# A change to a kernel

A Trainium2 kernel in Tile. Each change is traced through the code before it is run; then its result is given, and at the end why.

## The inputs

From the reference program:

~~~python
D_MODEL = 1024
BATCH = 1
SEQ = 1024
DEPTH = 1
DEC_BATCH = 1
DEC_SEQ = 64
PAST_LEN = 1024
CHUNK = 64
EPS = 1e-6
NEG_INF = -1e30
RET_HEADS = 4
RET_DK = 256
RET_DV = D_MODEL // RET_HEADS
ROPE_BASE = 10000.0
SWA_HEADS = 16
SWA_KV_HEADS = 2
SWA_GROUP = SWA_HEADS // SWA_KV_HEADS
SWA_HD = 64
WINDOW = 128
WIN_CHUNKS = WINDOW // CHUNK
REL_BUCKETS = 32
REL_MAX_DIST = 128
N_MEM = 256
MEM_HEADS = 4
MEM_HD = D_MODEL // MEM_HEADS
D_FF = -(-(8 * D_MODEL) // (3 * 256)) * 256
SPLIT_SIZES = (RET_HEADS * RET_DK, RET_HEADS * RET_DK, RET_HEADS * RET_DV, RET_HEADS * RET_DV,
               SWA_HEADS * SWA_HD, SWA_KV_HEADS * SWA_HD, SWA_KV_HEADS * SWA_HD, D_MODEL, D_MODEL)
SPLIT_OFFS = tuple(int(o) for o in np.cumsum(SPLIT_SIZES)[:-1])
D_IN = sum(SPLIT_SIZES)
kernel_name = 'hybrid_retention_swa_stream_step'
~~~

The reference program's inputs, by name, type and shape:

~~~text
x_prompt: float32 [1, 1024, 1024]
x_sample: float32 [1, 64, 1024]
cache_ret_state: float32 [1, 1, 4, 256, 256]
cache_swa_k: float32 [1, 1, 128, 2, 64]
cache_swa_v: float32 [1, 1, 128, 2, 64]
cache_mem_k: float32 [1, 1, 256, 4, 256]
cache_mem_v: float32 [1, 1, 256, 4, 256]
mem_prompt: float32 [1, 256, 1024]
rel_bias: float32 [32, 16]
g_attn: float32 [1, 1024]
w_in: float32 [1, 1024, 7424]
w_ret_out: float32 [1, 1024, 1024]
w_swa_out: float32 [1, 1024, 1024]
w_mix_out: float32 [1, 1024, 1024]
swa_sinks: float32 [1, 16]
g_cross: float32 [1, 1024]
g_mem: float32 [1, 1024]
w_cq: float32 [1, 1024, 1024]
w_mk: float32 [1, 1024, 1024]
w_mv: float32 [1, 1024, 1024]
w_co: float32 [1, 1024, 1024]
g_ffn: float32 [1, 1024]
w_gate: float32 [1, 1024, 2816]
w_up: float32 [1, 1024, 2816]
w_down: float32 [1, 2816, 1024]
g_final: float32 [1024]
~~~

## The kernel

This version passes the check below. Parts that the changes do not touch are left out, as marked.

~~~python
import math
from contextlib import ExitStack, contextmanager
import numpy as np
import concourse.bacc as bacc
import concourse.bass as bass
import concourse.tile as tile
from concourse import mybir
from concourse.bass_utils import run_bass_kernel_spmd
F32 = mybir.dt.float32
F32R = mybir.dt.float32r
AF = mybir.ActivationFunctionType
ALU = mybir.AluOpType
# ... lines 13 to 15 left out
P = 128
D = 1024
KT = D // P
SEQ = 1024
SMP = 64
T = SEQ + SMP
CH = ((0, 384), (384, 384), (768, 320))
CQ = ((0, 256), (256, 256), (512, 256), (768, 320))
BLK = 256
# ... lines 25 to 34 left out
HALF = T // 2
HC = HALF // 2
OPS = ("B11", "T1", "T2", "B21", "T3", "B22", "T4", "B12")
def shape_constants():
    f32 = np.float32
    half = 128
# ... lines 41 to 90 left out
class Kernel:
    def __init__(self, nc, tc, io, decay):
        self.nc, self.tc, self.io, self.decay = nc, tc, io, decay
        self.later = []
        self.refill = None
    def load(self, out, in_):
        return self.nc.sync.dma_start(out, in_).ins
    def store(self, out, in_):
        self.nc.sync.dma_start(out, in_)
    def split(self, src, hi, lo):
        self.last_cast = self.nc.scalar.copy(hi, src).ins
        return self.nc.vector.tensor_tensor(out=lo, in0=src, in1=hi.bitcast(F32), op=ALU.subtract).ins
    def unit(self, src, blocks, width=P, room=None):
        return self.unit_parts(self.unit_raw(src, blocks, width, room), blocks, width)
    def unit_raw(self, src, blocks, width=P, room=None):
        raw = room() if room else self.wp.tile([P, 1024], F32, tag="raw", bufs=2, name="raw")
        self.loaded = self.load(raw[:, :blocks * width].rearrange("p (a b) -> p a b", b=width), src)
        return raw
    def unit_parts(self, raw, blocks, width=P):
        parts, per = [], 512 // width
        for a in range(0, blocks, per):
            w = min(per, blocks - a) * width
            q = self.new_op()
            self.split(raw[:, a * width:a * width + w], q[:, 0, :w], q[:, 1, :w])
            parts += [(q[:, 0, i:i + width], q[:, 1, i:i + width]) for i in range(0, w, width)]
        return parts
    def new_op(self):
        return self.wp.tile([P, 2, 512], F32R, tag="wq", bufs=self.wbufs, name="wq")
    def mm3(self, ps, wh, wl, xh, xl, start, stop):
        mm = self.nc.tensor.matmul
        mm(ps, wh, xh, start=start, stop=False)
        mm(ps, wh, xl, start=False, stop=False)
        self.last_mm = mm(ps, wl, xh, start=False, stop=stop).ins
    def dense(self, unit, xs, c0, n):
        ps = self.dense_psum()
        nk = len(xs)
        for k in range(nk):
            self.mm3(ps[:, :n], *unit[k], xs[k][:, 0, c0:c0 + n], xs[k][:, 1, c0:c0 + n], k == 0, k == nk - 1)
# ... lines 129 to 134 left out
    def weight_ops(self, raws, n=512, skip=()):
        nc = self.nc
        half = [[raws[i][:, j * n:(j + 1) * n] for j in range(2)] for i in range(2)]
        (a11, a12), (a21, a22) = half
        add, sub = ALU.add, ALU.subtract
        w = {}
        def put(name, src):
            if name in skip:
                return
            q = w[name] = self.new_op()
            self.split(src, q[:, 0, :n], q[:, 1, :n])
# ... lines 146 to 159 left out
        return self.ps.tile([P, 2, 512], F32, tag="q", name="pq")
    def multiply(self, ps, w, xs, first=True, last=True):
        mm = self.nc.tensor.matmul
        for k, x in enumerate(xs):
            ks = slice(k * P, (k + 1) * P)
            start, stop = first and k == 0, last and k == len(xs) - 1
            for c in range(2):
                cs = slice(c * HC, (c + 1) * HC)
                mm(ps[:, c, :HC], w[:, 0, ks], x[:, 0, cs], start=start, stop=False)
                mm(ps[:, c, :HC], w[:, 0, ks], x[:, 1, cs], start=False, stop=False)
            for c in range(2):
                self.last_mm = mm(ps[:, c, :HC], w[:, 1, ks], x[:, 0, c * HC:(c + 1) * HC], start=False, stop=stop).ins
        return ps[:, :, :HC]
    def product(self, w, x, name, operand):
        ps = self.multiply(self.bank_pair(), w[name], x[operand])
        if self.refill is not None:
            self.refill(operand)
        return ps
    def plain_weights(self, raws, n=512):
        w = {}
        for j in range(2):
            for i in range(2):
                q = w[i, j] = self.new_op()
                self.split(raws[i][:, j * n:(j + 1) * n], q[:, 0, :n], q[:, 1, :n])
        return w
    def plain(self, w, x, emit, early=None):
        ps = {}
# ... lines 187 to 192 left out
        if early is not None:
            with self.tc.issue_after(self.last_mm):
                early()
        out = [part(i, 0, 1) for i in range(2)]
        out.append(part(0, 1, 1))
        with self.tc.issue_after(self.last_mm):
# ... lines 199 to 203 left out
    def strassen(self, w, x, emit, part=False):
# ... lines 205 to 207 left out
        ps = self.product(w, x, "P1", "B11")
        self.run_later()
        nc.scalar.copy(u1, ps)
# ... lines 211 to 213 left out
        ps = self.product(w, x, "P7", "T3")
# ... lines 215 to 218 left out
    def gained(self, dst, c0, n, src, g, k):
        nc = self.nc
        hi, lo = dst[:, 0, c0:c0 + n], dst[:, 1, c0:c0 + n]
        nc.scalar.mul(hi, src, g[:, k:k + 1])
        nc.vector.scalar_tensor_tensor(lo, src, g[:, k:k + 1], hi.bitcast(F32), ALU.mult, ALU.subtract)
    def add_square(self, acc, src, first, pool, n):
        nc = self.nc
        if first:
# ... lines 227 to 231 left out
    def rsqrt(self, out, ps, count, root=None, times=None):
        with self.tc.high_priority():
            self.rsqrt_steps(out, ps, count, root, times)
    def rsqrt_steps(self, out, ps, count, root, times):
# ... lines 236 to 245 left out
        if root is not None:
            nc.vector.tensor_tensor(out=root, in0=v, in1=out, op=ALU.mult)
        if times is not None:
            self.last_step = nc.vector.tensor_tensor(out=out, in0=out, in1=times, op=ALU.mult).ins
    def token_rstd(self, r, squares, spans, count, root=None, times=None):
        ps = self.norm_psum("pt")
        pv = ps[:, :2 * len(spans)].rearrange("p (t two) -> p t two", two=2)
        for i, (a, w) in enumerate(spans):
            for j, sq in enumerate(squares):
# ... lines 255 to 265 left out
    def spread(self, out, r):
# ... lines 267 to 270 left out
        for i, (a, w) in enumerate(spans):
            nc.tensor.matmul(pb[:, a:a + w], r[:, i:i + 1].broadcast_to([P, P]), self.ident, start=True, stop=True)
        nc.scalar.copy(out, pb[:, :n])
    def run(self):
        nc, tc, io = self.nc, self.tc, self.io
        with ExitStack() as ctx:
            cp = ctx.enter_context(tc.tile_pool(name="const", bufs=1, reuse_waits="tile"))
            self.np = ctx.enter_context(tc.tile_pool(name="norm", bufs=1, reuse_waits="tile"))
            dp = ctx.enter_context(tc.tile_pool(name="scratch", bufs=1, reuse_waits="tile", space=DRAM))
# ... lines 280 to 282 left out
            self.load(self.gains, io["g_all"])
# ... lines 284 to 286 left out
            self.root = cp.tile([P, len(CH), 3], F32, name="root")
# ... lines 288 to 296 left out
            self.d_swa = dp.tile([KT, P, T], F32, name="d_swa")
            self.d_gate = [dp.tile([KT, P, T], F32, name=f"d_gate{i}") for i in range(3)]
            self.d_mix = dp.tile([KT, P, T], F32, name="d_mix")
            self.d_h = [dp.tile([KT, P, T], F32, name=f"d_h{i}") for i in range(2)]
            self.d_op = dp.tile([len(OPS), FT // 2, P, HALF], F32, name="d_op")
            self.d_rb = dp.tile([16, 64 * 256], F32, name="d_rb")
            self.d_qkv = dp.tile([3, KT, P, T], F32, name="d_qkv")
            self.d_skv = dp.tile([2, P, T], F32, name="d_skv")
            self.d_sq = dp.tile([NPAIR // 2, P, 17, 2, 64], F32, name="d_sq")
            with ExitStack() as sctx:
                self.rings = [Ring(sctx.enter_context(tc.tile_pool(name=f"ring{i}", bufs=1, reuse_waits="tile", side="right")))
                              for i in range(2)]
                self.mem = sctx.enter_context(ExitStack())
# ... lines 310 to 316 stand in the diff
                rp = sctx.enter_context(tc.tile_pool(name="rf", bufs=1, reuse_waits="tile", side="right"))
                self.rstd_f = rp.tile([P, T], F32, name="rstd_f")
                self.temp = sctx.enter_context(ExitStack())
                self.new_b12(self.temp, side="right")
                self.cross_out_phase()
                self.ffn_phase()
    def weights(self, bufs):
        self.left.close()
        self.wbufs = bufs
        self.wp = self.left.enter_context(self.tc.tile_pool(name="weights", bufs=2, reuse_waits="tile"))
    def sums_pool(self, ctx):
        self.fp = ctx.enter_context(self.tc.tile_pool(name="fa", bufs=1, reuse_waits="tile"))
    @contextmanager
    def plain_psum(self, **where):
        with ExitStack() as ctx:
            pd = ctx.enter_context(self.tc.tile_pool(name="pd", bufs=3, reuse_waits="tile", space=PSUM, **where))
            self.dense_psum = lambda: pd.tile([P, 512], F32, tag="d", name="pd")
            yield
    def new_b12(self, ctx, **where):
        bp = ctx.enter_context(self.tc.tile_pool(name="b12", bufs=1, reuse_waits="tile", **where))
        self.b12 = bp.tile([P, 4, 2, HALF], F32R, name="b12")
    def busy(self, count):
        ps = self.bank_pair()[:, 0, :P]
        for i in range(count):
            self.last_mm = self.nc.tensor.matmul(ps, self.ones, self.ones, start=True, stop=True).ins
    def start_phase(self, ctx):
        nc, tc, io = self.nc, self.tc, self.io
# ... lines 344 to 351 left out
        raws = [self.wp.tile([P, 1024], F32, tag="raw", bufs=2, name="raw") for i in range(2)]
        def columns(j):
            for i in range(2):
                self.load(raws[i][:, j * 512:(j + 1) * 512].rearrange("p (k m) -> p k m", m=P), io["w_v"][i][:, 4 * j:4 * j + 4])
        def pieces(k0, t):
            hs = slice(t * HALF, (t + 1) * HALF)
            for k in range(k0, k0 + 4):
                x = xr()
                self.load(x, io["xT"][k, :, hs])
                nc.scalar.mul(self.xg[k][:, hs], x, g[:, k:k + 1])
        for n, (k0, t) in enumerate(((0, 0), (0, 1), (4, 0), (4, 1))):
            pieces(k0, t)
# ... lines 364 to 367 left out
        self.load(self.ident, io["c_ident"])
# ... lines 369 to 371 left out
    def token_squares(self):
        nc, tags = self.nc, ("kt", "vb", "ss", "st")
        for t in range(2):
            hs = slice(t * HALF, (t + 1) * HALF)
            for k in range(KT):
                x = self.ra.tile([P, HALF], F32, tag=tags[k % 4], bufs=1, name="xsq")
                self.load(x, self.io["xT"][k, :, hs])
# ... lines 379 to 384 left out
        ps = self.norm_psum("pt")
# ... lines 386 to 391 left out
    def spread_roots(self):
        for c0, n in ((0, 512), (512, 512), (1024, SMP)):
# ... lines 394 to 398 left out
            self.nc.scalar.copy(self.rstd[:, c0:c0 + n], pb[:, :n])
    def memory_phase(self, mp):
        nc, tc, io = self.nc, self.tc, self.io
        g_mem = self.gains[:, 4, :]
        mr = self.mem.enter_context(tc.tile_pool(name="mr", bufs=1, reuse_waits="tile", side="right"))
# ... lines 404 to 407 left out
        for k in range(KT):
            x = mp.tile([P, NMEM], F32, tag="mraw", bufs=2, name="mraw")
            self.load(x, io["memT"][:, k, :])
# ... lines 411 to 416 left out
            if k % 2:
                yield
        self.token_rstd(self.mtok, [macc], self.spans(NMEM), D)
        yield
        self.spread(macc, self.mtok)
        for m in range(KT):
            ps = self.dense(self.unit(io["w_mk"][m], KT, room=room), ms, 0, NMEM)
            o = out()
            nc.vector.tensor_tensor(out=o, in0=ps, in1=macc, op=ALU.mult)
            self.store(self.d_mk[m // 2, :, m % 2, :], o)
            self.store(io["o_mk"][m], o)
            yield
        for h in range(H):
            us = [self.unit(io["w_mv"][h, i], 4, 256, room) for i in range(2)]
            if h == H - 1:
                self.first_units = us
                yield
                return
            for t in range(2):
# ... lines 436 to 441 left out
                self.store(self.d_mv[h, :, t, :], o)
                self.store(io["o_mv"][t * P:(t + 1) * P, h * 256:(h + 1) * 256], o)
            yield
    def bias_table(self):
        nc, io = self.nc, self.io
# ... lines 447 to 449 left out
        self.load(table, io["rel_bias"])
        self.load(onehot, io["c_onehot"])
# ... lines 452 to 454 left out
        self.store(self.d_rb.rearrange("h (i c) -> h i c", c=256), rb.unsqueeze(1).broadcast_to([16, 64, 256]))
        row = self.np.tile([1, 16], F32, tag="row", bufs=1, name="row")
        self.load(row, io["sinks"])
        ps = self.norm_psum("ps")
# ... lines 459 to 462 left out
    def project_phase(self):
        nc, tc, io = self.nc, self.tc, self.io
        with ExitStack() as ctx:
# ... lines 466 to 472 left out
            first = self.start_phase(sctx)
            stage = self.early
            count = [0]
            half = lambda t: slice(t * HALF, (t + 1) * HALF)
# ... lines 477 to 480 left out
            def taken(ps, sb):
                o = staged()
                if sb is None:
                    nc.scalar.copy(o, ps)
# ... lines 485 to 487 left out
            def project(w, put, act=None, other=None):
                def emit(i, t, ps, sb):
                    o = taken(ps, sb)
                    (nc.vector if act is not None else nc.gpsimd).tensor_tensor(
                        out=o, in0=o, in1=self.rstd[:, half(t)], op=ALU.mult)
                    if act is not None:
                        nc.scalar.activation(o, o, act)
                    if other is not None:
                        r = op.tile([P, HALF], F32, tag="other", bufs=4, name="other")
                        self.load(r, other(i)[:, half(t)])
                        nc.gpsimd.tensor_tensor(out=o, in0=o, in1=r, op=ALU.mult)
                    put(i, t, o)
                cast = self.last_cast
                self.strassen(w, self.ops, emit)
                return cast
            def rotated(w, h, j):
                done = {}
                def emit(i, t, ps, sb):
# ... lines 506 to 509 left out
                    cos, sin = (rope[:, i, half(t)] for i in range(2))
# ... lines 511 to 516 left out
                    nc.gpsimd.tensor_tensor(out=a, in0=a, in1=sb, op=ALU.subtract)
                    nc.gpsimd.tensor_tensor(out=b, in0=b, in1=sa, op=ALU.add)
                    self.store(self.d_qkv[j, 2 * h, :, half(t)], a)
                    self.store(self.d_qkv[j, 2 * h + 1, :, half(t)], b)
                self.strassen(w, self.ops, emit)
            def values(w, h, by=self.strassen):
                def emit(i, t, ps, sb):
                    self.store(self.d_qkv[2, 2 * h + i, :, half(t)], taken(ps, sb))
                by(w, self.ops, emit)
            pair = lambda w, h: self.load_ops([io[w][2 * h + i] for i in range(2)])
            def queries(p):
                def put(i, t, o):
                    d = self.d_sq[p, :, :, i, :]
                    r = lambda x: x.rearrange("p (c q) -> p c q", q=64)
                    if t == 0:
                        self.store(d[:, 0:8, :], r(o[:, :512]))
                        self.store(d[:, 8, 0:32], o[:, 512:])
                    else:
                        self.store(d[:, 8, 32:64], o[:, :32])
                        self.store(d[:, 9:17, :], r(o[:, 32:]))
                return put
            values(first, 0, self.plain)
            first = pair("w_k", 0)
            sctx.close()
            stage, count = self.stage_tiles(), [0]
            with ExitStack() as rctx:
                self.ra = rctx.enter_context(tc.tile_pool(name="ra", bufs=1, reuse_waits="tile"))
                rope = self.ra.tile([P, 2, T], F32, name="rope")
                for t in range(2):
                    self.load(rope[:, :, half(t)], io["c_rope"][:, :, half(t)])
                for h in range(H):
                    rotated(pair("w_k", h) if h else first, h, 1)
                    if h == 0:
                        self.token_squares()
                    rotated(pair("w_q", h), h, 0)
                    if h == 0:
                        self.token_roots()
                        self.retention_setup()
                    else:
                        values(pair("w_v", h), h)
                    if h:
                        project(pair("w_sq", h - 1), queries(h - 1))
                    self.retention(h)
                    if h == 0:
# ... lines 561 to 566 stand in the diff
            op = ctx.enter_context(tc.tile_pool(name="op", bufs=1, reuse_waits="tile"))
# ... lines 568 to 575 stand in the diff
                    store = nc.gpsimd.dma_start if (idx, m) == (2, KT - 2) else nc.scalar.dma_start if idx else self.store
                    put = lambda i, t, o, idx=idx, m=m, store=store: store(self.d_gate[idx][m + i, :, half(t)], o)
                    other = None if idx else lambda i, m=m: self.d_ret[m + i]
                    with tc.issue_after(project(pair(w, m // 2), put, act, other)):
                        for i in range(steps.pop(0)):
                            if (idx, m, i) == (0, 6, 0):
                                with tc.issue_after(self.last_mm):
                                    next(memory)
                            else:
                                next(memory)
            next(memory)
            self.begin_swa()
    def retention_setup(self):
        nc, tab = self.nc, self.tab
        self.load(tab[:, 0], self.io["c_kdec"])
        self.load(tab[:, 1], self.io["c_gdec"])
# ... lines 592 to 608 left out
    def retention(self, h):
        nc, io = self.nc, self.io
# ... lines 611 to 613 left out
        self.load(dm, io["c_dmask"][h])
# ... lines 615 to 617 left out
        pair = lambda tag: ra.tile([P, 2, 2, BLK], F32R, tag=tag, bufs=1, name=tag)
# ... lines 619 to 622 left out
        for b in range(NBLK):
            c0 = b * BLK
            ks, qs, vf = pair("ks"), aside("qs"), new("vf")
            kraw, qraw = ks[:, 1].bitcast(F32), qs[:, 1].bitcast(F32)
            self.load(kraw, src(1, c0, BLK))
            self.load(vf, src(2, c0, BLK))
            self.load(qraw, src(0, c0, BLK))
            pk = self.turned(kraw, BLK)
            kt = pair("kt")
            for jt in range(2):
                kd = self.tok[:, 0, h, 2 * b + jt:2 * b + jt + 1]
                nc.scalar.mul(kt[:, 0, jt, :], pk[:, jt, :], kd)
                nc.vector.scalar_tensor_tensor(kt[:, 1, jt, :], pk[:, jt, :], kd, kt[:, 0, jt, :].bitcast(F32),
                                               ALU.mult, ALU.subtract)
            self.split(kraw, ks[:, 0], ks[:, 1])
            self.split(qraw, qs[:, 0], qs[:, 1])
            pv = self.turned(vf, BLK)
            vb = aside("vb")
            for jt in range(2):
                r = self.rtok[:, 2 * b + jt:2 * b + jt + 1]
                nc.scalar.mul(vb[:, 0, jt, :], pv[:, jt, :], r)
                nc.vector.scalar_tensor_tensor(vb[:, 1, jt, :], pv[:, jt, :], r, vb[:, 0, jt, :].bitcast(F32),
                                               ALU.mult, ALU.subtract)
            pss = self.bank("pss")
            for jt in range(2):
                js = slice(jt * P, (jt + 1) * P)
                for dt in range(2):
                    self.mm3(pss[:, jt, :], ks[:, 0, dt, js], ks[:, 1, dt, js], qs[:, 0, dt, :], qs[:, 1, dt, :],
# ... lines 651 to 653 left out
            for jt, first, a, n in ((0, 0, 0, BLK), (1, P, BLK, BLK - P)):
                nc.vector.scalar_tensor_tensor(sf[:, a:a + n], pss[:, jt, first:], self.rtok[:, 2 * b + jt:2 * b + jt + 1],
                                               dm[:, a:a + n], ALU.mult, ALU.mult)
            self.split(sf, ss[:, 0], ss[:, 1])
# ... lines 658 to 663 left out
            if b == 0:
                state = new("state")
                nc.scalar.copy(state, pkv)
# ... lines 667 to 669 left out
            for it in range(2):
# ... lines 671 to 674 left out
                if b > 0:
                    ts = slice(it * P, (it + 1) * P)
                    for dt in range(2):
                        self.mm3(po[:, it, :], qs[:, 0, dt, ts], qs[:, 1, dt, ts], st[:, 0, dt, :], st[:, 1, dt, :],
                                 False, dt == 1)
            if b < NBLK - 1:
                st = pair("st")
                self.split(state, st[:, 0], st[:, 1])
            self.ret_out(h, po, 2 * b, c0, BLK)
        self.store(io["o_rsp"][h].rearrange("(t p) e -> p t e", p=P), state)
# ... lines 685 to 687 left out
        self.load(s0, io["cstate"][h].rearrange("(t p) e -> p t e", p=P))
        vf = vf[:, :, :SMP]
        for j, x in ((1, kf), (2, vf), (0, qf)):
            self.load(x, src(j, SEQ, SMP))
# ... lines 692 to 709 left out
        self.store(io["o_rss"][h].rearrange("(t p) e -> p t e", p=P), s0)
        self.ret_out(h, po, 8, SEQ, SMP)
    def ret_out(self, h, po, t0, c0, n):
# ... lines 713 to 719 left out
        nc.scalar.copy(o[:w, :nt], po[:w, :nt])
# ... lines 721 to 731 left out
        self.store(self.d_ret[2 * h:2 * h + 2, :, c0:c0 + n].rearrange("t p c -> p t c"), turned[:, :, :n])
    def load_raws(self, srcs):
        raws = []
        for src in srcs:
            raw = self.wp.tile([P, 1024], F32, tag="raw", bufs=2, name="raw")
            self.load(raw.rearrange("p (k m) -> p k m", m=P), src)
            raws.append(raw)
        return raws
    def load_ops(self, srcs):
        return self.weight_ops(self.load_raws(srcs))
# ... lines 742 to 744 left out
    def mix_phase(self):
        with ExitStack() as ctx:
            filler = []
            def fill():
                pieces = self.filler()
                yield []
                yield [pieces] * 6
                count, steps, done = 48 - 10, 2 * 17, 0
                for i in range(steps):
                    goal = count * (i + 1) // steps
                    yield [pieces] * (goal - done)
                    done = goal
                yield [pieces] * 8
            self.swa(ctx, fill())
        self.merge_swa()
    def in_order(self, emit):
        with self.tc.issue_after(self.last_mm):
            return emit()
    def pieces(self, unit, xs, c0, n):
        ps = self.dense_psum()
        nk = len(xs)
        for k in range(nk):
            x = xs[k][:, :, c0:c0 + n]
            self.mm3(ps[:, :n], *unit[k], x[:, 0], x[:, 1], k == 0, k == nk - 1)
            if k == nk // 2 - 1:
                yield
        yield ps[:, :n]
    def swa(self, ctx, fill):
        nc, tc, io = self.nc, self.tc, self.io
        if True:
# ... lines 775 to 780 left out
            def keep():
                for src, o in ((kT, "o_sk"), (vT, "o_sv")):
                    self.store(io[o][0], src[:, SEQ - P:SEQ])
                    self.store(io[o][1], src[:, SEQ + SMP:KC])
            vtok = {}
            def values(lo):
                if lo not in vtok:
                    n = min(P, KC - lo)
                    pt = self.dense_psum()
                    self.last_mm = nc.tensor.transpose(pt[:n, :P], vT[:, lo:lo + n], self.ident).ins
                    vt = vtok[lo] = vts.pop(0)
                    nc.scalar.copy(vt[:n, :], pt[:n, :P])
                return vtok[lo]
            rows = [slice(v * 64, v * 64 + 64) for v in range(2)]
            units = [(v, i) for v in range(2) for i in range(2)]
            halves = [(c, hf) for c in range(17) for hf in range(2)]
# ... lines 797 to 801 left out
            def scores(c, hf):
                ks, j0, nk = keys(c)
# ... lines 804 to 807 left out
                for i in range(2):
                    for v in range(2):
                        self.last_mm = mm(pss[:, v, i * NKEY:i * NKEY + nk], qT[rows[v], 2 * hf + i, c % 4, :],
                                          kT[rows[v], ks:ks + nk], start=True, stop=True).ins
# ... lines 812 to 830 left out
                for v, i in units:
                    nc.scalar.activation(t[:, v, i, :nk], t[:, v, i, :nk], AF.Exp, bias=nm[:, v, i:i + 1],
                                         accum_out=den[:, v, i:i + 1])
                self.marks.append((ready, nc.scalar.activation(es, es, AF.Exp).ins))
# ... lines 835 to 840 left out
            def turn(c, hf):
                ks, j0, nk = keys(c)
                if hf == 0:
                    live[c] = [values(ks + k0) for k0 in range(0, nk, P)]
                t, vt = live.pop((c, hf)), live[c]
                parts = []
                for k0 in range(0, nk, P):
                    n = min(P, nk - k0)
                    pp = pw.tile([P, 512], F32, tag=f"pt{len(parts)}", name="pp")
                    for j, (v, i) in enumerate(units):
                        self.last_mm = nc.tensor.transpose(pp[:n, j * P:(j + 1) * P], t[:, v, i, k0:k0 + n], self.ident).ins
                    pT = sw.tile([P, 512], F32, tag=f"pT{len(parts)}", bufs=2, name="pT")
                    if len(parts) == 0:
                        nc.scalar.copy(pT[:n, :], pp[:n, :])
                    else:
                        nc.vector.tensor_copy(pT[:n, :], pp[:n, :])
                    parts.append((vt[k0 // P], pT, n))
                live[c, hf] = parts
            def weigh(c, hf):
                parts = live.pop((c, hf))
# ... lines 861 to 863 left out
                for j, (val, pT, n) in enumerate(parts):
# ... lines 865 to 873 left out
                if c % 2 == 1 or c == 16:
                    n = 128 if c % 2 == 1 else 64
                    c0 = (c // 2) * P
                    self.store(self.d_swa[:, :, c0:c0 + n].rearrange("m p c -> p m c"),
                               osb.rearrange("p m a q -> p m (a q)")[:, :, :n])
            n = len(halves)
            for i in range(-2, n):
                if i > 0:
                    self.in_order(lambda: weigh(*halves[i - 1]))
                if i + 2 < n:
                    self.in_order(lambda: scores(*halves[i + 2]))
                if i >= 0:
                    self.in_order(lambda: turn(*halves[i]))
                for pieces in next(fill):
                    self.in_order(lambda: next(pieces, None))
                if i == -2:
                    with tc.high_priority(), tc.issue_after(self.last_operand):
                        self.tokens(vT, 1, "cvT")
                if i == 2:
                    with tc.issue_after(self.last_operand):
                        self.load_queries(qTs, 4)
                if i == 8:
                    with tc.issue_after(self.last_operand):
                        keep()
            self.in_order(lambda: weigh(*halves[n - 1]))
            for pieces in next(fill):
                self.in_order(lambda: next(pieces, None))
    def begin_swa(self):
        tc, flat = self.tc, [t.rearrange("p a b -> p (a b)") for t in self.ring_tiles(0, KT, "swin", F32)]
        self.flat, self.kT = flat, flat[0][:, :KC]
        self.bias = flat[2][:, :NPAIR * NKEY].rearrange("p (a b) -> p a b", b=NKEY)
        self.qTs = [t[:, :16 * 2 * 64].rearrange("p (i c e) -> p i c e", i=4, c=4) for t in (flat[1], flat[7])]
        self.lds = [t[:, i * 384:(i + 1) * 384] for t in (flat[3], flat[6]) for i in range(5)]
        with tc.high_priority():
            self.tokens(self.kT, 0, "ckT")
            self.load_queries(self.qTs, 0)
            for e in range(2):
                src = self.d_rb.rearrange("(p e) c -> e c p", e=2)[e, 63:63 + 64 * 255, :]
                src = src.rearrange("(i c) p -> i p c", c=255)[:, :, :NKEY]
# ... lines 913 to 919 stand in the diff
        self.load(dst[:, SEQ + P:], self.d_skv[i, :, SEQ:])
# ... lines 921 to 940 stand in the diff
        self.load(qTs[c // 4 % 2][:, :, :nq, :].rearrange("p i c e -> p i (c e)"), src)
    def ring_tiles(self, i, n, what, dt=F32R):
        return [self.rings[i].tile(f"{what}{k}", dt) for k in range(n)]
    def m_major(self, units, chunks, tail=3, lead=0):
        n = len(units)
        groups = [range(lead)] if lead else []
        groups += [range(m, m + 1) for m in range(lead, n - tail)] + [range(n - tail, n)]
        for ms in groups:
            us = [units[m]() for m in ms]
            for c in chunks:
                for m, u in zip(ms, us):
                    yield m, u, c
    def filler(self):
# ... lines 954 to 959 stand in the diff
                for k in range(KT):
                    x = self.ms[k][:, :, t * P:(t + 1) * P]
                    self.mm3(ps[:, :256], x[:, 0], x[:, 1], *us[k // 4][k % 4], k == 0, k == KT - 1)
                    if k == 3:
                        yield
                o = ld()[:, :256]
                with tc.high_priority():
                    self.values_out = nc.scalar.mul(o, ps[:, :256], self.mtok[:, t:t + 1]).ins
# ... lines 968 to 987 stand in the diff
            bp = ctx.enter_context(tc.tile_pool(name="bq", bufs=2, reuse_waits="tile"))
            pn = ctx.enter_context(tc.tile_pool(name="pnb", bufs=1, reuse_waits="tile", space=PSUM))
            self.norm_psum = lambda name: pn.tile([P, 512], F32, tag="n", name=name)
            ld = lambda: bp.tile([P, 384], F32, tag="ld", bufs=8, name="ld")
            unit = lambda w: [lambda m=m: self.unit(io[w][m], KT) for m in range(KT)]
            swas = self.ring_tiles(0, KT, "swa")
            for c0, n in CH:
                for k in range(KT):
                    a = ld()
                    self.load(a[:, :n], self.d_swa[k, :, c0:c0 + n])
                    self.split(a[:, :n], swas[k][:, 0, c0:c0 + n], swas[k][:, 1, c0:c0 + n])
            mixs = self.ring_tiles(1, KT, "mix")
            for m, u, (c0, n) in self.m_major(unit("w_swa_out"), CH, lead=2):
                g, a = ld(), ld()
                self.load(g[:, :n], self.d_gate[2][m, :, c0:c0 + n])
                self.load(a[:, :n], self.d_mix[m, :, c0:c0 + n])
# ... lines 1004 to 1006 left out
                self.split(a[:, :n], mixs[m][:, 0, c0:c0 + n], mixs[m][:, 1, c0:c0 + n])
            self.xs = self.ring_tiles(0, KT, "xc")
            for m, u, (c0, n) in self.m_major(unit("w_mix_out"), CH):
                x = ld()
                self.load(x[:, :n], io["xT"][m, :, c0:c0 + n])
# ... lines 1012 to 1014 left out
                self.store(self.d_h[0][m, :, c0:c0 + n], x)
# ... lines 1016 to 1018 left out
                if m == KT - 1:
                    root = self.root[:, c0 // 384, :]
                    self.later.append(lambda acc=acc, root=root: self.to_rstd(acc, acc, root=root))
    def cross_phase(self):
        nc, tc, io = self.nc, self.tc, self.io
        mm = nc.tensor.matmul
        with ExitStack() as ctx:
            cp = ctx.enter_context(tc.tile_pool(name="cp", bufs=1, reuse_waits="tile"))
# ... lines 1027 to 1030 left out
            def small_softmax(ps, rows, units, p):
                nm = cp.tile([P, 2], F32, tag="nm", bufs=2, name="cnm")
                den = cp.tile([P, 2], F32, tag="den", bufs=2, name="cden")
                nc.vector.tensor_reduce(nm[:rows, :units], ps[:rows, :units, :], AX.X, ALU.max)
                nc.vector.tensor_scalar(nm[:rows, :units], nm[:rows, :units], -1.0 / 16, None, ALU.mult)
                for i in range(units):
                    nc.scalar.activation(p[:rows, i, :], ps[:rows, i, :], AF.Exp, bias=nm[:rows, i:i + 1], scale=1.0 / 16,
                                         accum_out=den[:rows, i:i + 1])
                nc.vector.reciprocal(den[:rows, :units], den[:rows, :units])
                for i in range(units):
                    nc.vector.tensor_scalar(p[:rows, i, :], p[:rows, i, :], den[:rows, i:i + 1], None, ALU.mult)
            def attend(h):
                us = [self.unit(io["w_cq"][2 * h + i], KT) for i in range(2)]
                hl = []
                for src in (self.d_mk, self.d_mv):
                    raw = t2("mraw")
                    self.load(raw, src[h])
                    s = cp.tile([P, 2, 2, 256], F32R, tag=f"m{len(hl)}", bufs=1, name="mkv")
                    self.split(raw, s[:, 0], s[:, 1])
                    hl.append(s)
                mk, mv = hl
                outs[h] = self.ring_tiles(1, 2, "co")
                for c0, n in CQ:
# ... lines 1054 to 1057 left out
                    qs = cp.tile([P, 2, 2, 256], F32R, tag="qs", bufs=2, name="cqs")
                    self.split(qf, qs[:, 0], qs[:, 1])
# ... lines 1060 to 1064 left out
                    for t in range(2):
                        for dt in range(2):
                            q = qs[:, :, dt, t * P:(t + 1) * P]
# ... lines 1068 to 1075 left out
                    self.split(pt, pT[:, 0], pT[:, 1])
# ... lines 1077 to 1082 left out
                    for dt in range(2):
                        o = outs[h][dt]
                        self.split(po[:, dt, :], o[:, 0, c0:c0 + 256], o[:, 1, c0:c0 + 256])
                ck, cv = t2("ck"), t2("cv")
                self.load(ck, io["cmkT"][h])
                self.load(cv, io["cmv"][h])
# ... lines 1089 to 1102 left out
                for dt in range(2):
                    o = outs[h][dt]
                    self.split(po[:, dt, :SMP], o[:, 0, SEQ:T], o[:, 1, SEQ:T])
# ... lines 1106 to 1108 left out
    def cross_out_phase(self):
        nc, tc, io = self.nc, self.tc, self.io
        with ExitStack() as ctx:
            cq = ctx.enter_context(tc.tile_pool(name="cq", bufs=1, reuse_waits="tile"))
            ctx.enter_context(self.plain_psum(side="right"))
            pn = ctx.enter_context(tc.tile_pool(name="pnc", bufs=1, reuse_waits="tile", space=PSUM, side="right"))
# ... lines 1115 to 1118 left out
            units = [lambda m=m: self.unit(io["w_co"][m], KT) for m in range(KT)]
            norms, rs = [], []
            for m, u, (c0, n) in self.m_major(units, CH, tail=2):
# ... lines 1122 to 1125 left out
                self.load(x, self.d_h[0][m, :, c0:c0 + n])
                ps = self.dense(u, self.couts, c0, n)
                nc.vector.tensor_tensor(out=x, in0=ps, in1=x, op=ALU.add)
                self.store(self.d_h[1][m, :, c0:c0 + n], x)
# ... lines 1130 to 1133 left out
                if m == KT - 1:
                    root = self.root[:, c0 // 384, :]
                    def first(acc=acc, root=root):
                        rs.append(self.some_rstd(acc, times=root))
                    norms.append((first, lambda acc=acc, i=len(norms): self.spread(acc, rs[i])))
# ... lines 1139 to 1153 left out
    def quarters(self, k):
        lo, hi = self.xg[k], self.xg[k + 4]
        return lo[:, :HALF], lo[:, HALF:], hi[:, :HALF], hi[:, HALF:]
    def put_op(self, name, k, src):
        o = self.ops[name][k]
        self.split(src, o[:, 0], o[:, 1])
    def put_sum(self, name, k, out, a, b):
        self.nc.vector.tensor_tensor(out=out, in0=a, in1=b, op=ALU.subtract)
        self.put_op(name, k, out)
    def operands_early(self):
        self.op_tiles(0, ("B11", "T1"))
        b12 = self.ops["B12"] = [self.b12[:, k] for k in range(4)]
        qs = [self.quarters(k) for k in range(4)]
        for k in range(4):
            self.put_op("B11", k, qs[k][0])
        for k in range(4):
            self.put_op("B12", k, qs[k][1])
# ... lines 1171 to 1174 left out
    def operands_late(self, sums=None):
        self.op_tiles(1, ("B21", "B22", "T2", "T3"))
        qs = [self.quarters(k) for k in range(4)]
        for k, (b11, b12, b21, b22) in enumerate(qs):
            self.put_op("B21", k, b21)
        for k, (b11, b12, b21, b22) in enumerate(qs):
            self.put_op("B22", k, b22)
        if sums is not None:
            sums()
            self.other_sums()
    def other_sums(self):
        qs = [self.quarters(k) for k in range(4)]
# ... lines 1187 to 1194 left out
        nc, tc, io = self.nc, self.tc, self.io
# ... lines 1196 to 1206 left out
    def gate_up(self, pairs):
        nc, io = self.nc, self.io
        pair = lambda w, fs: self.load_ops([io[w][f] for f in fs])
        first = self.plain_weights(self.load_raws([io["w_gate"][f] for f in pairs[0]]))
# ... lines 1211 to 1220 left out
        for n, fs in enumerate(pairs):
# ... lines 1222 to 1264 left out
            if n == 1:
                self.temp.close()
                more = self.temp.enter_context(self.tc.tile_pool(name="hl2", bufs=6, reuse_waits="tile", side="right"))
# ... lines 1268 to 1294 left out
    def down(self, starts):
        nc, io = self.nc, self.io
# ... lines 1297 to 1300 left out
        half = lambda m, t: y[m][:, t * HALF:(t + 1) * HALF]
# ... lines 1302 to 1327 left out
                raws = [self.wp.tile([P, 1024], F32, tag="raw", bufs=2, name="raw") for i in range(2)]
# ... lines 1329 to 1352 left out
        for m in range(0, KT, 2):
            raw = self.wp.tile([P, 1024], F32, tag="raw", bufs=2, name="raw")
# ... lines 1355 to 1364 left out
    def finish(self, y, rest):
# ... lines 1366 to 1370 left out
        def product(c, m, q, xs):
            ps = bank()[:, :HC]
            for k, x in enumerate(xs):
                ks = slice(k * P, (k + 1) * P)
# ... lines 1375 to 1460 left out
def halves(w):
    k, m = w.shape
    return np.ascontiguousarray(w.reshape(2, 4, P, m // 256, 256).transpose(3, 0, 2, 1, 4))
def kernel(**inputs):
# ... lines 1465 to 1479 left out
    arr["w_sq"] = tiles(part[4].reshape(D, 2, 8, 64).transpose(0, 2, 1, 3).reshape(D, D))
    arr["w_sk"] = tiles(part[5])[0]
    arr["w_sv"] = tiles(part[6])[0]
    arr["w_ga"] = tiles(part[7])
    arr["w_gb"] = tiles(part[8])
    arr["w_ret_out"] = tiles(a["w_ret_out"][0])
# ... lines 1486 to 1498 left out
    io = {k: nc.dram_tensor(k, v.shape, mybir.dt.from_np(v.dtype), kind="ExternalInput").ap() for k, v in arr.items()}
# ... lines 1500 to 1503 left out
    for k, s in outs.items():
        io[k] = nc.dram_tensor(k, s, F32, kind="ExternalOutput").ap()
# ... lines 1506 to 1519 left out
~~~

## The check

Each version is built for the chip and then run in the instruction-level simulator with its race detector on. The run must end, and the outputs must be finite and agree with the reference within bounds. A version can fail by a data race, a semaphore race, a deadlock, NaN or inf, wrong values, a read of memory that it has not written, or a refusal by the build. The simulator fills memory that was never written with NaN and refuses most reads of bytes that still belong to an earlier tile. Tile gives a tile its slot at its first write; tiles of one tag take their slots in the order in which the code first writes them, while other ready work may be reordered; a deadlock over slots is found when the kernel is built. The race detector takes semaphore waits and drains, with what follows from them, as order. Queue order serves between TensorE's matmuls and transposes, except in the row-tile case below; on another engine it does not order a compute instruction's write after an earlier compute instruction's read, whatever the distance. It also counts as data races, when nothing orders them, two engines on one PSUM bank and 32-partition quadrant, reads included; two matmuls from different row tiles of one tiling mode into one bank and quadrant; and two Pool instructions in which different Q7 cores both read or both write the same 16 partitions, the cores being counted from each operand's start partition. A wait on an engine's compute instruction covers its earlier compute instructions. Most reads of SBUF or PSUM bytes last written under another tensor's name are refused, padding included.

## Change 1, to the kernel above

~~~diff
--- before.py
+++ after.py
@@ -310,7 +310,7 @@
                 self.left = sctx.enter_context(ExitStack())
                 self.weights(5)
                 self.project_phase()
-                with self.plain_psum():
+                with self.plain_psum(side="right"):
                     self.mix_phase()
                     self.mem.close()
                     self.cross_phase()
@@ -561,6 +561,8 @@
                         self.spread_roots()
                     if h == 1:
                         self.bias_table()
+            project(self.load_ops((io["w_sk"], io["w_sv"])), lambda i, t, o: self.store(self.d_skv[i, :, half(t)], o))
+            project(pair("w_sq", 3), queries(3))
             fctx.close()
             self.weights(6)
             self.sums_pool(ctx)
@@ -568,8 +570,6 @@
             mp = ctx.enter_context(tc.tile_pool(name="mp", bufs=1, reuse_waits="tile"))
             self.dense_psum = lambda: self.norm_psum("pd")
             memory = self.memory_phase(mp)
-            project(self.load_ops((io["w_sk"], io["w_sv"])), lambda i, t, o: self.store(self.d_skv[i, :, half(t)], o))
-            project(pair("w_sq", 3), queries(3))
             steps = [0, 0, 0, 0, 1, 2, 2, 3, 3, 3, 2, 0]
             for idx, w, act in ((1, "w_ga", AF.Sigmoid), (0, "w_rg", AF.Silu), (2, "w_gb", AF.Sigmoid)):
                 for m in range(0, KT, 2):
@@ -913,7 +913,7 @@
                 self.loaded = self.load(self.bias[e * 64:(e + 1) * 64], src)
         self.rets = [self.rings[1].tile(f"ret{k}", slot=i) for k, i in enumerate((0, 1, 4, 5, 6, 7, 2, 3))]
         self.marks = []
-        self.first_out = self.unit_parts(self.ret_operands(*CH[0]), KT)
+        self.first_loads()
     def tokens(self, dst, i, cache):
         self.load(dst[:, :SEQ], self.d_skv[i, :, :SEQ])
         self.load(dst[:, SEQ:SEQ + P], self.io[cache])
@@ -921,20 +921,35 @@
     def ld(self):
         self.lds.append(self.lds.pop(0))
         return self.lds[-1]
-    def later_operands(self, c0, n):
+    def first_loads(self):
+        nc, (c0, n) = self.nc, CH[0]
+        after, self.first = self.loaded, []
+        raw = self.unit_raw(self.io["w_ret_out"][0], KT)
+        for k in range(KT):
+            a = self.ld()[:, :n]
+            with self.tc.issue_after(after):
+                self.last_operand = self.load(a, self.d_gate[0][k, :, c0:c0 + n])
+            r = self.rets[k][:, :, c0:c0 + n]
+            self.first.append((a, r[:, 0], r[:, 1]))
+            nc.scalar.copy(r[:, 0], a)
+        qs = [self.new_op() for i in range(2)]
+        for i, q in enumerate(qs):
+            a = raw[:, i * 512:(i + 1) * 512]
+            nc.scalar.copy(q[:, 0], a)
+            self.first.insert(i * 5, (a, q[:, 0], q[:, 1]))
+        self.first_out = [(q[:, 0, i:i + P], q[:, 1, i:i + P]) for q in qs for i in range(0, 512, P)]
+    def first_low(self):
+        with self.tc.issue_after(self.marks[-1][0]):
+            for a, hi, lo in self.first:
+                self.nc.vector.tensor_tensor(out=lo, in0=a, in1=hi.bitcast(F32), op=ALU.subtract)
+    def later_operands(self, c0, n, ks):
         a, b = self.marks[-1]
-        with self.tc.issue_after(a), self.tc.issue_after(b), self.tc.issue_after(self.values_out):
-            self.ret_operands(c0, n)
-    def ret_operands(self, c0, n):
-        after, raw = self.loaded, None
-        for k in range(KT):
-            if k == 5 and c0 == 0:
-                raw = self.unit_raw(self.io["w_ret_out"][0], KT)
-            a = self.ld()
-            with self.tc.issue_after(after):
-                self.last_operand = self.load(a[:, :n], self.d_gate[0][k, :, c0:c0 + n])
-            self.split(a[:, :n], self.rets[k][:, 0, c0:c0 + n], self.rets[k][:, 1, c0:c0 + n])
-        return raw
+        with self.tc.issue_after(a), self.tc.issue_after(b):
+            for k in ks:
+                x = self.ld()[:, :n]
+                with self.tc.issue_after(self.last_operand):
+                    self.last_operand = self.load(x, self.d_gate[0][k, :, c0:c0 + n])
+                self.split(x, self.rets[k][:, 0, c0:c0 + n], self.rets[k][:, 1, c0:c0 + n])
     def load_queries(self, qTs, c):
         nq = min(4, 17 - c)
         src = self.d_sq[:, :, c:c + nq].rearrange("i p c a q -> p i (c a q)")
@@ -954,6 +969,7 @@
         nc, tc, io = self.nc, self.tc, self.io
         if True:
             ld, rets = self.ld, self.rets
+            self.first_low()
             us, h = self.first_units, H - 1
             for t in range(2):
                 ps = self.dense_psum()
@@ -968,20 +984,28 @@
                 nc.gpsimd.dma_start(self.d_mv[h, :, t, :], o)
                 nc.gpsimd.dma_start(io["o_mv"][t * P:(t + 1) * P, h * 256:(h + 1) * 256], o)
                 yield
-            for m in range(KT):
-                with tc.issue_after(self.last_operand):
-                    u = self.unit(io["w_ret_out"][m], KT) if m else self.first_out
-                for i, (c0, n) in enumerate(CH):
-                    if m == 0 and i < 2:
-                        self.later_operands(*CH[i + 1])
-                    g = ld()
-                    self.load(g[:, :n], self.d_gate[1][m, :, c0:c0 + n])
-                    for ps in self.pieces(u, rets, c0, n):
-                        if ps is None:
-                            yield
-                    nc.vector.tensor_tensor(out=g[:, :n], in0=ps, in1=g[:, :n], op=ALU.mult)
-                    self.store(self.d_mix[m, :, c0:c0 + n], g[:, :n])
-                    yield
+            with tc.issue_after(self.values_out):
+                units = {0: self.first_out, 1: self.unit(io["w_ret_out"][1], KT)}
+            order = [(m, c) for c in range(3) for m in range(2)] + [(m, c) for m in range(2, KT) for c in range(3)]
+            halves = [range(4), range(4, KT)]
+            extra = {2: (1, 0), 3: (1, 1), 5: (2, 0), 7: (2, 1)}
+            step = 0
+            for m, c in order:
+                c0, n = CH[c]
+                if m not in units:
+                    units[m] = self.unit(io["w_ret_out"][m], KT)
+                u, g = units[m], ld()
+                self.load(g[:, :n], self.d_gate[1][m, :, c0:c0 + n])
+                for ps in self.pieces(u, rets, c0, n):
+                    if step in extra:
+                        i, j = extra.pop(step)
+                        self.later_operands(*CH[i], halves[j])
+                    step += 1
+                    if ps is None:
+                        yield
+                nc.vector.tensor_tensor(out=g[:, :n], in0=ps, in1=g[:, :n], op=ALU.mult)
+                self.store(self.d_mix[m, :, c0:c0 + n], g[:, :n])
+                yield
     def merge_swa(self):
         nc, tc, io = self.nc, self.tc, self.io
         with ExitStack() as ctx:
~~~

### Trace

1. Hunks in order.
   - `plain_psum(side="right")`: the three `pd` banks move to the other end of PSUM.
   - Projections of `w_sk`/`w_sv` and `w_sq` 3 move ahead of `fctx.close()` and `weights(6)`. They touch tags `raw` and `wq`, the stage tiles, `d_skv` and `d_sq`.
   - `begin_swa` ends with `first_loads()`.
   - New `first_loads`, `first_low` and per-half `later_operands` touch the ten `lds` slots, `rets`, one `raw` and two `wq`.
   - `filler` calls `first_low()`.
   - The unit loop interleaves m=0 and m=1, with operand loads at steps 2, 3, 5 and 7.

2. PSUM side. Does `pd` still fit, and is the pool order legal? The count is unchanged: `bufs=3` of `[P, 512]` F32, 2048 bytes each, is three banks. The pool is opened before `mix_phase` and closed after `cross_phase`, so its lifetime is nested. `cross_out_phase` already opens `self.plain_psum(side="right")` after it has closed, so the argument is accepted for PSUM. The pools of `swa` are in left-out lines; their sum with `pd` is what it was. The Trainium skill makes two engines on one bank and quadrant an error, and the banks of live tiles stay disjoint wherever the pool sits.

3. Moved projections. Which names might not yet exist? `half`, `pair` and `queries` are defined above the loop. `op` is bound only later, but `op.tile` sits under `if other is not None`, and both calls pass no `other`. The stage tiles come from `stage, count = self.stage_tiles(), [0]`. The old calls used the same ones after `fctx.close()`, and the printed lines 564 to 570 make no new ones, so those tiles live on both sides. `self.rstd` is made by `spread_roots` at h=0.

4. Weight and sum pools for these two: `wbufs` is 5 and the earlier pools are open, as they are for `project(pair("w_sq", h - 1), queries(h - 1))` in the same loop with the same shapes. The `with` of `ra` has ended, and `project` names no `ra` tile. Queries 0, 1 and 2 come from the loop, 3 from the moved line, so all of `d_sq` is written before `load_queries`. `d_skv` is written before `tokens`. Both are now written earlier, never later.

5. `first_loads`, slots. `lds` has 10 entries of 384 columns: 5 × 384 = 1920 per flat tile of 2 × 1088 = 2176, inside the tile. Eight `ld()` calls take slots 0 to 7. Each `a` is read by `nc.scalar.copy` now and again in `first_low`. Could another `ld()` overwrite one in between? Between the two, `swa` runs only `scores` at i=-2 and -1 and `tokens`/loads into other flat tiles. After `first_loads`, the printed lines call this `ld()` only in `filler` and in `later_operands`, which `filler` calls, all after `first_low`. The two values outputs take slots 8 and 9, then g of (0,0) takes slot 0, whose subtract is already traced, so the tracked write-after-read holds it.

6. `first_low` needs a mark. The list `fill` gives `[]` at i=-2 and `[pieces] * 6` at i=-1. The generator body thus starts at i=-1, after `scores` for halves 0 and 1 have appended to `self.marks`. The index `[-1]` is valid.

7. Written before read: each `r[:, 0]` for columns 0 to 383 is written by `first_loads`, each `r[:, 1]` by `first_low`, both ahead of (0,0). `q` blocks: raw columns 0–511 go to q0 and 512–1023 to q1, giving eight pairs in k order. `insert(0)` and then `insert(5)` only order the subtracts. Engines and dtypes are those of `split`: ScalarE copy into F32R, VectorE subtract with a bitcast input, all in SBUF.

8. `wq` slots, six. `first_units`: two units of 4 blocks, width 256, per=2, so 2 tiles each, 4 in all. `first_out` takes 2, filling the pool. Unit 1 needs 2: could it wait for ever? Its casts follow `issue_after(self.values_out)`, which reads the last values product, and the slots it needs are freed by those same matmuls. At (2,0) unit 2 takes the other two `first_units` slots; live are units 0 (if unfinished), 1 and 2, six tiles. At (3,0) unit 3 needs the `first_out` slots, whose last reader is (0,2), earlier in order. No circle appears.

9. `raw`, two slots. `first_loads` holds one until `first_low`; unit 1 takes the other; unit 2 waits for the first, read last by subtracts that depend only on earlier loads, earlier copies and an earlier `ready` mark. `ready` is set in left-out lines, so its engine is not visible. Any edge it gives still points from earlier traced code to later.

10. Steps by hand. `pieces` yields twice per (m,c): None, then the result. (0,0) has steps 0, 1; (1,0) has 2, 3; (0,1) has 4, 5; (1,1) has 6, 7; (0,2) has 8, 9. CH[1] is loaded at 2 (k 0–3) and 3 (k 4–7), ahead of (0,1). CH[2] is loaded at 5 and 7, ahead of (0,2). Every column of `rets` is written before its product.

11. Does `later_operands` overwrite the g of the running product? (1,0) takes g, then 4 + 4 slots: nine of ten, so g survives. (0,1): g plus 4. (1,1): g plus 4. After step 3, `ps` still names the result, since the helper does not bind it. The `pd` bank stays held until the multiply.

12. Yield count: values give 4, products 24 × 2 = 48, total 52. `fill` asks 6 + 38 + 8 = 52, so the last store is traced. Order covers c 0–2 for m 0, 1 and then m 2–7: 24 pairs, none twice. `issue_after` blocks in the generator contain no yield.

13. Lost edges: `issue_after(self.values_out)` on later operands and `issue_after(self.last_operand)` on units. Each only steered one engine's issue; the data order of `lds`, `raw`, `wq` and `rets` comes from Tile's own tracking of those tiles. `last_operand` is set in `first_loads`, before `swa` reads it.

14. No fault stands. The riskiest access is the delayed read of the eight `a` slots and `raw` in `first_low`; the call `self.first_low()` placed ahead of every `ld()` of `filler` closes it. A left-out PSUM pool line in `swa` or a slot order problem is the remaining doubt. The forecast is a pass.

Verdict before the run: it passes the check (chance of passing: 87 in 100).

### Result

The version passed the check. It also gave the right result on a Trainium2 chip.

## Why change 1 passed

A near version read memory that it had not written, or went out of bounds:

~~~text
RuntimeError: Attempt to read data for sbuf tensor ret4_9728 (id: 828) accessed memory that's potentially conflicting with
  - T3_249 (line 90, 
~~~

From that version to this one:

~~~diff
--- before.py
+++ after.py
@@ -989,5 +989,5 @@
             order = [(m, c) for c in range(3) for m in range(2)] + [(m, c) for m in range(2, KT) for c in range(3)]
             halves = [range(4), range(4, KT)]
-            extra = {2: (1, 0), 3: (1, 1), 7: (2, 0), 9: (2, 1)}
+            extra = {2: (1, 0), 3: (1, 1), 5: (2, 0), 7: (2, 1)}
             step = 0
             for m, c in order:
~~~

The place that could most easily break is when the column blocks of `rets` are filled. Inside `for ps in self.pieces(u, rets, c0, n)`, the body runs after `pieces` has issued half a product: blocks 0 to 3 before the first yield, 4 to 7 before the second. An operand loaded in the body is therefore too late for the half just issued.

By that count (0,2) issues its halves before the bodies of steps 8 and 9. `extra = {2: (1, 0), 3: (1, 1), 5: (2, 0), 7: (2, 1)}` writes CH[2] at 5 and 7, and CH[1] at 2 and 3 before (0,1) at 4 and 5.

The near version put `(2, 1)` at 9. The second half of (0,2) had then already read `ret4` to `ret7`, columns 768 to 1087, with no write before it in the code. Its message names `ret4`, the first tile of that half, and bytes still under `T3`, likely the ring slot's former tile. Its `(2, 0)` at 7 was still in time. The rule, that most reads need bytes last written under the same tile's name, comes from the stated check and the message. The near version on a chip: not run.

The trace in hindsight. The forecast was right. Step 10 decided it: its counts, steps 8 and 9 for (0,2) with CH[2] loaded at 5 and 7, recount correctly. It did not spell out that the body follows the matmuls of its half, which is what makes 9 too late. Step 14 ranked the delayed reads in `first_low` as riskiest, whereas the near version broke on the operand schedule. The recounts of steps 8, 11 and 12 also hold: six `wq` tiles, nine of ten `lds` slots, 52 yields. Steps 2, 3 and 9 rested partly on left-out lines (the pools of `swa`, `fctx` and `stage_tiles`, `ready`). The passing run settles the doubts about PSUM space and slot order left open in step 14.

To carry over. When operand writes are interleaved with a generator's yields, count which matmuls each resumption has already issued before the loop body runs, and check that every column block is written ahead of the half that reads it.
